# A change to a kernel

A Trainium2 kernel in raw Bass. Each change is traced through the code before it is run; then its result is given, and at the end why.

## The inputs

From the reference program:

~~~python
D_MODEL = 1024
BATCH = 1
SEQ = 128
DEPTH = 1
DEC_BATCH = 1
DEC_SEQ = 512
PAST_LEN = 256
GRID_W = 64
RET_HEADS = 4
RET_KD = D_MODEL // 8
RET_VD = D_MODEL // 4
RET_CHUNK = 128
DIFF_HEADS = 8
DIFF_HD = D_MODEL // 16
Q_BLOCK = 128
ROPE_BASE = 10000.0
N_GROUPS = 4
EXPERTS_PER_GROUP = 8
N_EXPERTS = N_GROUPS * EXPERTS_PER_GROUP
EXPERT_TOP_K = 2
EXPERT_FF = D_MODEL // 4
NORM_EPS = 1e-6
RET_QK_W = RET_HEADS * RET_KD
RET_V_W = RET_HEADS * RET_VD
DIFF_QK_W = DIFF_HEADS * 2 * DIFF_HD
DIFF_V_W = DIFF_HEADS * 2 * DIFF_HD
IN_WIDTHS = (RET_QK_W, RET_QK_W, RET_V_W, RET_V_W, DIFF_QK_W, DIFF_QK_W, DIFF_V_W, D_MODEL, D_MODEL)
IN_SPLITS = tuple(sum(IN_WIDTHS[:i + 1]) for i in range(len(IN_WIDTHS) - 1))
IN_W = sum(IN_WIDTHS)
kernel_name = 'hybrid_retention_diffattn_hmoe_diffusion_step'
F32 = jnp.float32
~~~

The reference program's inputs, by name, type and shape:

~~~text
x_prompt: float32 [1, 128, 1024]
x_sample: float32 [1, 512, 1024]
cache_diff_k: float32 [1, 1, 256, 8, 2, 64]
cache_diff_v: float32 [1, 1, 256, 8, 128]
state_ret_fwd: float32 [1, 1, 4, 128, 256]
state_ret_bwd: float32 [1, 1, 4, 128, 256]
c: float32 [1, 1024]
c_ctx: float32 [1024]
w_ada: float32 [1, 1024, 6144]
b_ada: float32 [1, 6144]
norm1_g: float32 [1, 1024]
norm2_g: float32 [1, 1024]
w_in: float32 [1, 1024, 8192]
ret_decay_fwd: float32 [1, 4]
ret_decay_bwd: float32 [1, 4]
ret_norm_g: float32 [1, 1024]
diff_lambda_q1: float32 [1, 64]
diff_lambda_k1: float32 [1, 64]
diff_lambda_q2: float32 [1, 64]
diff_lambda_k2: float32 [1, 64]
diff_subln_g: float32 [1, 128]
w_ret_o: float32 [1, 1024, 1024]
w_diff_o: float32 [1, 1024, 1024]
w_o: float32 [1, 1024, 1024]
router_group_w: float32 [1, 1024, 4]
router_group_b: float32 [1, 4]
router_expert_w: float32 [1, 1024, 32]
router_expert_b: float32 [1, 32]
moe_w_gate: float32 [1, 32, 1024, 256]
moe_w_up: float32 [1, 32, 1024, 256]
moe_w_down: float32 [1, 32, 256, 1024]
final_norm_g: float32 [1024]
~~~

## The kernel

This version passes the check below. Parts that the changes do not touch are left out, as marked.

~~~python
from contextlib import ExitStack
import numpy as np
import concourse.bass as bass
from concourse import mybir
F32 = mybir.dt.float32
F32R = mybir.dt.float32r
I32 = mybir.dt.int32
U32 = mybir.dt.uint32
ALU = mybir.AluOpType
ACT = mybir.ActivationFunctionType
AXX = mybir.AxisListType.X
P = 128
D = 1024
KC = D // P
NT = 5
PT = NT - 1
# ... lines 17 to 19 left out
AH, DH = 8, 64
CTX = 256
KEYS = 512 + CTX
GRP, EPG, NE, FF = 4, 8, 32, 256
BLK = 64
PAIRS = NE // 2
OVER = 20
SLOTS = (NE + OVER) * BLK
NPAIR = (NE + OVER) // 2
EPS = 1e-6
BIG = 1e30
def host_constants():
# ... lines 32 to 35 left out
    parts["ident"] = np.eye(P, dtype=np.float32)
# ... lines 37 to 49 left out
    parts = {k: parts[k] for k in ("rel_f", "rel_b", "on_f", "on_b", "pos_f", "pos_b", "ident", "kpos", "cos", "sin")}
# ... lines 51 to 56 left out
    r["before"] = (i[:, None] < i[None, :]) * 1.0
    r["ones"] = np.ones((P, P))
# ... lines 59 to 73 left out
def build(nc, a, o, coff, roff, nconst, nroute):
    ctx = ExitStack()
    with ctx:
# ... lines 77 to 85 left out
        arena = sb("arena", [P, 198 * KB])
# ... lines 87 to 93 left out
        setup_n = coff["ident"][0]
# ... lines 95 to 136 left out
        x1 = tiles(0, NT, D)
# ... lines 138 to 140 left out
        h2T = at(142, KC * NT * P).rearrange("p (k t) -> p k t", k=KC)
        scale2, shift2 = tiles(162, 2, D), tiles(170, 2, D)
        h2, square2 = tiles(130, 2, D), at(138, D)
        route = at(118, nroute)
        R = lambda k: route[:, roff[k][0]:roff[k][1]]
        rw = at(124, KC * 36).rearrange("p (k n) -> p k n", k=KC)
        rb = at(125.5, 36)
        n2_row = at(126, D)
# ... lines 149 to 157 left out
        fin_t = tiles(28, 2, D)
        scr_at = [178]
        def scratch(n):
            v = at(scr_at[0], n)
            scr_at[0] += -(-n // 8) / 32
            return v
        logits = scratch(NT * 36).rearrange("p (t n) -> p t n", t=NT)
        g_max, g_idx, g_sum, p_top = [scratch(NT) for _ in range(4)]
        g_eq, g_hot, g_diff = [scratch(NT * GRP).rearrange("p (t n) -> p t n", t=NT) for _ in range(3)]
        e_m, e_eq = [scratch(NT * NE).rearrange("p (t n) -> p t n", t=NT) for _ in range(2)]
        hot = scratch(2 * NT * NE).rearrange("p (k t n) -> p k t n", k=2, t=NT)
        e_max, e_idx = scratch(2 * NT).rearrange("p (k t) -> p k t", k=2), scratch(2 * NT).rearrange("p (k t) -> p k t", k=2)
        e_x, e_den = scratch(NT), scratch(NT)
# ... lines 171 to 177 stand in the diff
        cmp_p = scratch(2 * NT * (NPAIR - 1)).rearrange("p (x m) -> p x m", m=NPAIR - 1)
        hot_all = scratch(2 * NT * P)
        hot_pos = hot_all.rearrange("p (x n) -> p x n", n=P)
        low_p = hot_all[:, 0:NE * NE].rearrange("p (e f) -> p e f", e=NE)
        val_pair = scratch(2 * NT * NPAIR).rearrange("p (x n) -> p x n", n=NPAIR)
        ov_cmp = scratch(OVER * NE).rearrange("p (j e) -> p j e", j=OVER)
        ov_f, n_ov_f = scratch(OVER), scratch(1)
        assert scr_at[0] <= 198, scr_at[0]
        row_idx = sb("row_idx", [P, NPAIR], U32)
        idx_now = sb("idx_now", [P, 1], U32)
        y_idx = sb("y_idx", [P, 2 * NT], U32)
        w_tok = sb("w_tok", [P, 2, NT])
        ov_exp, n_ov = sb("ov_exp", [P, OVER], I32), sb("n_ov", [P, 1], I32)
        ssq, msq, rstd = sb("ssq", [P, NT]), sb("msq", [P, NT]), sb("rstd", [P, NT])
# ... lines 192 to 208 left out
        B = lambda i: ps[:, i, :]
        psf = ps[:].rearrange("p b n -> p (b n)")
        score = [psf[:, 2 * N512:2 * N512 + KEYS], psf[:, 2 * N512 + KEYS:2 * N512 + 2 * KEYS]]
        h2_dram = nc.dram_tensor("h2_rows", [NT * P, D], F32).ap()
# ... lines 213 to 219 left out
        WHOLE = ["wr0", "wr1", "wd0", "wd1", "wo0", "wo1"]
# ... lines 221 to 231 left out
        plan = []
        dense = []
        def put_dense(*item):
            plan.append(("dense", len(dense)))
            dense.append(item)
        def emit(item):
            if item[0] == "cv":
                plan.append(item)
            else:
                put_dense(*item)
        def unit(s, hh):
            out = []
            i = unit_at[(s, hh)]
            for t in range(NT):
                out.append(("mm", s, t, hh))
                if t == 2 and i + 1 < N_SPLIT:
                    out.append(("cv", i + 1))
# ... lines 249 to 251 left out
        plan.append(("cv", 0))
        for t in range(2):
            for half in range(2):
                put_dense("T4", "h", t, half)
        ada_k = [(r, k) for r in (1, 2) for k in range(KC)]
        n = 0
        for item in [x for s in ("rq", "rk", "rv0", "rv1") for x in section(s)]:
# ... lines 259 to 261 left out
            if item[1] == "rq" and item[3] == 0 and item[2] + 2 < NT:
                for half in range(2):
                    put_dense("T4", "h", item[2] + 2, half)
            n += 1
            if n % 2 == 0 and ada_k:
                plan.append(("ada",) + ada_k.pop(0))
# ... lines 268 to 282 left out
        for item in [x for s in ("dq0", "dk0", "dv0") for x in section(s)]:
            emit(item)
            if item[0] != "cv":
                if n % 2:
                    plan.extend(gaps.get(n // 2, []))
                n += 1
        plan.append(("ret_end",))
        for s, hh, half in (("rg0", 0, None), ("rg0", 1, None), ("rg1", 0, 0), ("rg1", 1, 1)):
            for item in unit(s, hh):
                emit(item)
                if half is not None and item[0] == "mm" and item[2]:
                    put_dense("T4", "o", item[2] - 1, half)
            if half is not None:
                put_dense("T4", "o", PT, half)
        def prep(h, i):
            put_dense("T4", "prep", h, i)
        steps = [(h, t) for h in range(AH) for t in range(NT)]
        def attention(half, work):
            for i in range(3):
                prep(4 * half, i)
            mine = [s for s in range(len(steps)) if steps[s][0] // 4 == half]
            extra = {4 * half + h: [(4 * half + h + 1, i) for i in range(3)] for h in range(3)}
            share = [work[len(work) * j // len(mine):len(work) * (j + 1) // len(mine)] for j in range(len(mine))]
            for j, s in enumerate(mine):
                h, t = steps[s]
                plan.append(("S", s))
# ... lines 309 to 312 left out
                plan.append(("AT", s))
                if j:
                    plan.append(("PV", s - 1))
            plan.append(("PV", mine[-1]))
        attention(0, [x for s in ("gr0", "gr1", "gd0", "gd1") for x in section(s)])
        for s in ["dq1", "dk1", "dv1"]:
            for item in section(s):
                emit(item)
        attention(1, [x for s in ("wr0", "wr1") for x in section(s)])
        plan.append(("att_end",))
        for s in ("wd0", "wd1"):
            for t in range(NT):
                if s == "wd0":
                    put_dense("T4", "od", t, 0)
                    put_dense("T4", "od", t, 1)
                put_dense("mm", s, t, None)
# ... lines 329 to 337 stand in the diff
            if kind == "T4":
                return "A" if what == "prep" or n % 2 == 0 else "D"
            return "D" if what[:2] in ("rg", "wr", "wd", "wo") else "A"
        count = {"A": 0, "D": 0}
        freed = []
        for n in range(len(dense)):
            e = final_engine(n)
            count[e] += 1
            freed.append((e, count[e]))
        rope_at = {}
        for item in dense:
            if item[0] == "mm" and item[1][:2] in ("dq", "dk") and item[2] < PT and item[3] == 1:
                rope_at[item[1:3]] = len(rope_at) + 1
        gate_at = {}
        for item in dense:
# ... lines 353 to 355 left out
        for item in dense:
# ... lines 357 to 359 left out
        unit_end = {n: unit_at[(item[1], item[3])] for n, item in enumerate(dense) if item[0] == "mm" and item[2] == PT}
# ... lines 361 to 366 left out
        for e in plan:
# ... lines 368 to 383 left out
        pe_dense, freed_a, freed_d = sem("pe_dense"), sem("freed_a"), sem("freed_d")
# ... lines 385 to 389 left out
        pe_scores, max_ready, exp_done, mixed_ready = sem("pe_scores"), sem("max_ready"), sem("exp_done"), sem("mixed_ready")
# ... lines 391 to 393 left out
        pe_at, at_read, pe_pv, pv_read = sem("pe_at"), sem("at_read"), sem("pe_pv"), sem("pv_read")
        od_scaled, x1_ready = sem("od_scaled"), sem("x1_ready")
        st_mod, st_ret, st_kv = sem("st_mod"), sem("st_ret"), [sem("st_kv0"), sem("st_kv1")]
        st_fill = sem("st_fill")
        st_h2 = [sem("st_h2_0"), sem("st_h2_1")]
        ld_x1, ld_g1, ld_route, ld_row2 = sem("ld_x1"), sem("ld_g1"), sem("ld_route"), sem("ld_row2")
        st_sq2, pool2, h2_ready, pe_h2, h2_read, pe_logits = (sem(x) for x in
            ("st_sq2", "pool2", "h2_ready", "pe_h2", "h2_read", "pe_logits"))
        route_d, route_a, pe_rank, pe_table, idx_ready = (sem(x) for x in
            ("route_d", "route_a", "pe_rank", "pe_table", "idx_ready"))
# ... lines 404 to 410 left out
        (ov_free, ov_idx, ov_x, ov_w, ov_xt, ov_xr, ov_gu, ov_tanh, ov_half, ov_act, ov_aT, ov_ar, ov_dn, ov_ya,
         ov_yd, ov_st, ov_over) = (sem("ov_" + x) for x in ("free", "idx", "x", "w", "xt", "xr", "gu", "tanh", "half",
                                   "act", "aT", "ar", "dn", "ya", "yd", "st", "over"))
# ... lines 414 to 418 left out
        def wait_freed(eng, n):
            e, v = freed[n]
            eng.wait_ge(freed_a if e == "A" else freed_d, v)
# ... lines 422 to 424 left out
        def _(sp):
# ... lines 426 to 474 left out
            def fill_out():
                for i in range(OVER * BLK // (NT * P)):
                    r0 = NE * BLK + i * NT * P
# ... lines 478 to 491 left out
            def gate_out(n):
                _, s, t, hh = dense[n]
                v = spill_at[dense[n][1:]]
# ... lines 495 to 505 left out
            def residual():
# ... lines 507 to 510 left out
                for t in range(NT):
                    src = a["x_prompt"][0] if t == PT else a["x_sample"][0][t * P:(t + 1) * P, :]
                    sp.dma_start(x1[:, t, :], src).then_inc(ld_x1, 16)
# ... lines 514 to 520 left out
            def load_expert(e, slot):
                load_gate_up(e, slot)
                load_down(e, slot)
            for e in plan:
                if e[0] == "ada":
                    i = e[1] * KC + e[2]
                    if i + 2 < 3 * KC:
                        load_ada(i + 2)
                    if i == 3 * KC - 1:
                        mod_out()
                elif e[0] == "U" and e[1] in (3, 4) and e[2] == 1:
                    state_out_dma(e[1] - 3)
                elif e[0] == "ret_end":
                    sp.wait_ge(pe_rt, NT)
# ... lines 535 to 540 stand in the diff
                elif e[0] == "att_end":
                    residual()
                    load_expert(0, 0)
                    load_expert(1, 1)
                elif e[0] == "dense":
                    n = e[1]
                    item = dense[n]
                    if item[1][:2] in ("gr", "gd"):
                        gate_out(n)
                    if n in unit_end:
                        i = unit_end[n]
                        if i + 2 < len(UNITS):
                            load_w(i + 2)
                        if item[1][:2] == "dk" and item[3] == 1:
# ... lines 555 to 562 left out
                        sp.wait_ge(pe_dense, n + 1)
                        load_gates(1, gd_t, ld_gd)
                    elif n == last_of["wd1"]:
                        sp.wait_ge(pe_dense, n + 1)
                        sp.dma_start(route, a["route"]).then_inc(ld_route, 16)
                        sp.dma_start(rw[:, :, 0:GRP], a["router_group_w"][0].rearrange("(k p) n -> p k n", p=P)).then_inc(ld_route, 16)
                        sp.dma_start(rw[:, :, GRP:36], a["router_expert_w"][0].rearrange("(k p) n -> p k n", p=P)).then_inc(ld_route, 16)
                        sp.dma_start(rb[:, 0:GRP], a["router_group_b"][0].partition_broadcast(P)).then_inc(ld_route, 16)
                        sp.dma_start(rb[:, GRP:36], a["router_expert_b"][0].partition_broadcast(P)).then_inc(ld_route, 16)
                        sp.dma_start(n2_row, a["norm2_g"][0].partition_broadcast(P)).then_inc(ld_route, 16)
                    elif item == ("T4", "m", PT, 1):
                        sp.wait_ge(pe_dense, n + 1)
                        for i in range(2):
                            sp.dma_start(scale2[:, i, :], mod_dram[i, 4 * D:5 * D].partition_broadcast(P)).then_inc(ld_row2, 16)
# ... lines 577 to 585 stand in the diff
            load_expert(3, 3)
            for i in range(2):
                sp.dma_start(g2_rows[:, i, :], mod_dram[i, 5 * D:6 * D].partition_broadcast(P)).then_inc(ld_fin, 16)
            sp.dma_start(fin_row, a["final_norm_g"].partition_broadcast(P)).then_inc(ld_fin, 16)
            def pair_io(p, par, load):
                if load:
                    sp.wait_ge(pe_gu, p + 1)
                    for i in range(2):
                        load_gate_up(2 * p + 4 + i, 2 * par + i)
                    sp.wait_ge(pe_dn, p + 1)
                    for i in range(2):
                        load_down(2 * p + 4 + i, 2 * par + i)
                sp.wait_ge(y_a, p + 1)
                sp.wait_ge(y_d, p + 1)
# ... lines 600 to 608 left out
            with sp.Fori(0, OVER // 2) as j:
                with sp.If(n_over > 2 * j):
                    sp.wait_ge(ov_free, j + 1)
                    for i in range(2):
                        e = sp.value_load(ov_exp[0:1, bass.ds(2 * j + i, 1)], min_val=0, max_val=NE - 1)
# ... lines 614 to 634 left out
        def _(pe):
            ident = C("ident")
            pe.wait_ge(ld_const, 32)
            pe.wait_ge(dve_set, 1)
            pe.transpose(B(7)[:, 0:41], rows[0:41, :], ident[0:41, 0:41]).then_inc(pe_set, 1)
# ... lines 640 to 650 left out
            def mod_columns(r):
# ... lines 652 to 654 left out
                for m in range(4):
                    mm = pe.transpose(B(2)[:, m * P:(m + 1) * P], mod_rows[:, r, m * P:(m + 1) * P], ident)
# ... lines 657 to 660 left out
            def dense_item(n):
                item = dense[n]
# ... lines 663 to 665 left out
                if item[0] == "mm":
                    _, s, t, hh = item
# ... lines 668 to 687 left out
                else:
                    _, what, t, half = item
# ... lines 690 to 717 left out
                    for k in range(4):
                        mm = pe.transpose(out[:, k * P:(k + 1) * P], src[k], ident)
                mm.then_inc(pe_dense, 1)
            def update(e):
                _, u, half, b = e
                dirn, t = UPDATES[u]
                ub, sc = order[e]
                pe.wait_ge(u_keys, u + 1)
                if ub:
                    pe.wait_ge(u_read, ub)
                if b == 4 and sc:
                    pe.wait_ge(sc_masked, sc)
                for i in range(2):
                    h = 2 * half + i
# ... lines 732 to 741 stand in the diff
                        mod_columns(e[1])
                elif e[0] == "U":
                    update(e)
                elif e[0] == "RT":
                    t = e[1]
                    if n_rt:
                        pe.wait_ge(rt_read, n_rt)
                    if n_rt == 0:
                        pe.wait_ge(mod_cols, 3)
                    for h in range(RH):
                        pe.transpose(B(2)[:, h * P:(h + 1) * P], rq[:, t, h * P:(h + 1) * P], ident)
                    for h in range(RH):
                        mm = pe.transpose(B(3)[:, h * P:(h + 1) * P], rk[:, t, h * P:(h + 1) * P], ident)
                    mm.then_inc(pe_rt, 1)
                    n_rt += 1
                elif e[0] == "SC":
# ... lines 758 to 762 left out
                    for h in range(RH):
                        mm = pe.matmul(B(4)[:, h * P:(h + 1) * P], rkT[:, h * P:(h + 1) * P], rqT[:, h * P:(h + 1) * P],
                                       start=(h == 0), stop=(h == RH - 1), skip_group_check=True)
                    mm.then_inc(pe_sc, 1)
                elif e[0] == "O":
# ... lines 768 to 776 left out
                    for h in range(RH):
                        out = B(5 + h // 2)[:, (h % 2) * RV:(h % 2 + 1) * RV]
                        mm = pe.matmul(out, sm[:, h * P:(h + 1) * P], rv[:, t, h * RV:(h + 1) * RV],
                                       start=(h % 2 == 0), stop=(t == PT and h % 2 == 1), skip_group_check=True)
                        if t != PT:
                            pe.matmul(out, qf[:, h * P:(h + 1) * P], state_f[:, h * RV:(h + 1) * RV],
                                      start=False, stop=False, skip_group_check=True)
                            mm = pe.matmul(out, qb[:, h * P:(h + 1) * P], states_b[:, t, h * RV:(h + 1) * RV],
                                           start=False, stop=(h % 2 == 1), skip_group_check=True)
                    mm.then_inc(pe_o, 1)
                elif e[0] == "S":
                    s = e[1]
                    h, t = steps[s]
# ... lines 790 to 797 left out
                    for c in range(2):
# ... lines 799 to 802 left out
                        for lo, hi in spans:
                            keys = kT[h % 2][:, lo:hi] if t < PT else kT[h % 2][:, KEYS:KEYS + P]
                            mm = pe.matmul(score[c][:, lo:hi], q, keys, start=True, stop=True, skip_group_check=True)
                    mm.then_inc(pe_scores, 1)
                elif e[0] == "AT":
                    s = e[1]
                    h, t = steps[s]
                    pe.wait_ge(mixed_ready, s + 1)
                    if s:
                        pe.wait_ge(at_read, s)
                    else:
                        pe.wait_ge(o_read, NT)
                    for k in range(6 if t < PT else 1):
                        mm = pe.transpose(B(5 + k // 4)[:, (k % 4) * P:(k % 4 + 1) * P], mixed[:, k * P:(k + 1) * P], ident)
                    mm.then_inc(pe_at, 1)
                elif e[0] == "PV":
                    s = e[1]
                    h, t = steps[s]
                    c0 = P * (h % 4)
                    pe.wait_ge(at_read, s + 1)
                    if s:
                        pe.wait_ge(pv_read, s)
                    else:
                        pe.wait_ge(u_read, 2 * len(UPDATES))
                    if t == 0:
                        wait_freed(pe, where[("mm", f"dv{h // 4}", PT)])
                    if t == PT:
                        mm = pe.matmul(B(7)[:, 0:P], mixedT[s % 2][:, 0:P], dv[:, PT, c0:c0 + P], start=True, stop=True)
                    else:
                        for k in range(6):
# ... lines 833 to 865 stand in the diff
            mm.then_inc(pe_table, 1)
            def gathered(slot):
                for k in range(KC):
                    mm = pe.transpose(B(k // 4)[:, (k % 4) * P:(k % 4 + 1) * P], xg[:, slot, k * P:(k + 1) * P], ident)
                return mm
            def gate_up(slot, e0, bank_at):
                for k in range(KC):
                    for i in range(2):
                        mm = pe.matmul(B(bank_at)[BLK * i:BLK * (i + 1), :], xgT[slot][:, k, BLK * i:BLK * (i + 1)],
                                       w_gu[e0 + i][:, k, :, :].rearrange("p g f -> p (g f)"), start=(k == 0), stop=(k == KC - 1))
                return mm
            def hidden(slot):
                for k in range(2):
                    mm = pe.transpose(B(4)[:, k * P:(k + 1) * P], act_a[:, slot, k * P:(k + 1) * P], ident)
# ... lines 880 to 935 left out
        def _(act):
            chain = [0]
            def link(ins):
                chain[0] += 1
                ins.then_inc(act_chain, 1)
                act.wait_ge(act_chain, chain[0])
            act.wait_ge(ld_small, 16 * 16)
            act.activation(rows_t[0:16, :], rows[0:16, :], ACT.Tanh, scale=0.5).then_inc(act_set, 1)
            for t in range(NT):
# ... lines 945 to 948 left out
                act.activation(square_t, xn[:, t, :], ACT.Square, accum_out=ssq[:, t:t + 1]).then_inc(ssq_ready, 1)
# ... lines 950 to 966 left out
            def dense_item(n):
                item = dense[n]
                src = B(n % 2)
                if item[0] == "T4":
                    if freed[n][0] != "A":
                        return
                    _, what, t, half = item
                    act.wait_ge(pe_dense, n + 1)
                    if what == "prep":
                        h, i = t, half
                        if i == 0:
                            if h < 2:
                                act.wait_ge(dve_set, 8)
                            act.copy(qz[h % 2][0:DH, 0, :], src[0:DH, :])
                            ins = act.copy(qz[h % 2][DH:P, 1, :], src[DH:P, :])
                        elif i == 1:
                            ins = act.copy(kT[h % 2][:, 0:512], src)
                        else:
                            act.copy(kT[h % 2][:, 512:KEYS + P], src[:, 0:3 * P])
                            act.copy(qzp[h % 2][0:DH, 0, :], src[0:DH, 3 * P:4 * P])
                            ins = act.copy(qzp[h % 2][DH:P, 1, :], src[DH:P, 3 * P:4 * P])
# ... lines 988 to 1009 left out
                _, s, t, hh = item
# ... lines 1011 to 1033 left out
                    if s[2] == "1" and t == PT:
                        act.wait_ge(st_kv[0], 16 * 2)
                if s == "dq0" and t == 0:
                    act.wait_ge(dve_set, 6)
                dst = {"rq": rq, "rk": rk, "rv": rv, "dq": dq, "dk": dk, "dv": dv}[kind]
                c0 = N256 * hh + (N512 * int(s[2]) if kind == "rv" else 0)
                free(act.copy(dst[:, t, c0:c0 + N256], src), n)
            def high_part(n):
                _, _, t, half = dense[n]
                wait_freed(act, n)
                act.copy(h_hi[:, 4 * half:4 * half + 4, t * P:(t + 1) * P],
                         h_full[:, 4 * half:4 * half + 4, t * P:(t + 1) * P]).then_inc(h_rounded, 1)
            for e in plan:
                if e[0] == "dense":
# ... lines 1048 to 1053 stand in the diff
                    act.copy(w_hi[i % 2][:], w_raw[i % 2]).then_inc(w_rounded, 1)
                elif e[0] == "RT":
                    i = RET.index(e[1])
                    act.wait_ge(pe_rt, i + 1)
                    if i == 0:
                        act.wait_ge(mod_cols, 3)
                        act.wait_ge(st_mod, 16 * 8)
                    else:
                        act.wait_ge(pe_sc, i)
                        if i > 1:
                            act.wait_ge(q_scaled, i - 1)
                    act.copy(rqT, B(2))
                    act.copy(rkT, B(3)).then_inc(rt_read, 1)
                elif e[0] == "O":
                    i = RET.index(e[1])
                    act.wait_ge(pe_o, i + 1)
                    act.copy(ret[:, e[1], 0:N512], B(5))
                    act.copy(ret[:, e[1], N512:D], B(6)).then_inc(o_read, 1)
                elif e[0] == "S":
                    s = e[1]
                    h, t = steps[s]
                    n = KEYS if t < PT else P
                    act.wait_ge(max_ready, s + 1)
                    if s:
                        act.wait_ge(mixed_ready, s)
                    for c in range(2):
                        act.activation(probs[:, c, 0:n], score[c][:, 0:n], ACT.Exp, bias=neg_mx[:, s % 2, c:c + 1],
                                       scale=DH ** -0.5, accum_out=den[:, s % 2, c:c + 1]).then_inc(exp_done, 1)
                elif e[0] == "AT":
                    s = e[1]
                    act.wait_ge(pe_at, s + 1)
                    if steps[s][1] < PT:
                        act.copy(mixedT[s % 2][:, 0:N512], B(5))
                        act.copy(mixedT[s % 2][:, N512:KEYS], B(6)[:, 0:CTX]).then_inc(at_read, 1)
                    else:
                        act.copy(mixedT[s % 2][:, 0:P], B(5)[:, 0:P]).then_inc(at_read, 1)
                elif e[0] == "PV":
                    s = e[1]
                    h, t = steps[s]
                    act.wait_ge(pe_pv, s + 1)
                    if s == 0:
                        act.wait_ge(pe_o, NT)
# ... lines 1096 to 1111 stand in the diff
            act.activation(e_x, e_x, ACT.Exp).then_inc(route_a, 1)
            def pair(p, par):
                act.wait_ge(pe_xt, p + 1)
                for i in range(2):
                    ins = act.copy(xgT[par][:, 4 * i:4 * i + 4, :], B(i).rearrange("p (k n) -> p k n", k=4))
                ins.then_inc(xt_read, 1)
            def pair_gate(p, par):
                act.wait_ge(pe_gu, p + 1)
                act.activation(act_t[:, par, :], B(2 + par)[:, 0:FF], ACT.Tanh, scale=0.5).then_inc(gu_tanh, 1)
            def pair_hidden(p, par):
                act.wait_ge(pe_aT, p + 1)
                act.copy(act_aT[par], B(4)[:, 0:2 * P].rearrange("p (k n) -> p k n", k=2)).then_inc(aT_read, 1)
            def pair_rows(p, par, turn, first=False):
                act.wait_ge(pe_dn, p + 1)
                if not first:
                    act.wait_ge(st_y[par], 16 * turn)
                act.copy(y_out[:, par, 0:N512], B(5)).then_inc(y_a, 1)
# ... lines 1129 to 1146 left out
            with act.Fori(0, OVER // 2) as j:
                with act.If(n_over > 2 * j):
                    act.wait_ge(ov_xt, j + 1)
                    for i in range(2):
                        ins = act.copy(xgT[0][:, 4 * i:4 * i + 4, :], B(i).rearrange("p (k n) -> p k n", k=4))
# ... lines 1152 to 1155 left out
                    act.copy(act_aT[0], B(4)[:, 0:2 * P].rearrange("p (k n) -> p k n", k=2)).then_inc(ov_ar, 1)
                    act.wait_ge(ov_dn, j + 1)
                    act.copy(y_out[:, 0, 0:N512], B(5)).then_inc(ov_ya, 1)
                with act.Else():
                    act.nop()
            for t in range(NT):
                act.wait_ge(y_used, t + 1)
                act.activation(y1[:, t % 2, :], x1[:, t, :], ACT.Square, accum_out=ssq[:, t:t + 1]).then_inc(fin_sq, 1)
        @block.vector
        def _(dve):
            chain = [0]
            def link(ins):
                chain[0] += 1
                ins.then_inc(dve_chain, 1)
                dve.wait_ge(dve_chain, chain[0])
# ... lines 1171 to 1197 left out
            for t in range(NT):
                dve.tensor_scalar(xn[:, t, :], xn[:, t, :], rstd[:, t:t + 1], None, ALU.mult).then_inc(xn_ready, 1)
# ... lines 1200 to 1220 left out
            def dense_item(n):
                item = dense[n]
                src = B(n % 2)
                if item[0] == "T4":
                    if freed[n][0] != "D":
                        return
                    _, what, t, half = item
# ... lines 1228 to 1247 left out
                _, s, t, hh = item
# ... lines 1249 to 1292 left out
                elif kind == "wo":
                    dve.wait_ge(pe_dense, n + 1)
                    dve.wait_ge(ld_x1, 16 * NT)
                    dve.wait_ge(ld_g1, 32)
                    m = merge_t[:, n % 2, :]
                    if n_out[0]:
                        dve.wait_ge(x1_ready, n_out[0])
                    n_out[0] += 1
                    free(dve.tensor_tensor(m, src, g1_rows[:, 1 if t == PT else 0, c0:c0 + N512], ALU.mult), n)
                    wait_freed(dve, n)
                    dve.tensor_tensor(x1[:, t, c0:c0 + N512], x1[:, t, c0:c0 + N512], m, ALU.add).then_inc(x1_ready, 1)
            def low_part(n):
                _, _, t, half = dense[n]
# ... lines 1306 to 1317 stand in the diff
                    dve.tensor_tensor(w_lo[i % 2][:], w_raw[i % 2], w_hi[i % 2][:].bitcast(F32), ALU.subtract).then_inc(w_split, 1)
                elif e[0] == "ada":
                    if e[2] == KC - 1:
                        ada_rows_out(e[1])
                elif e[0] == "U":
                    _, u, half, b = e
                    dirn, t = UPDATES[u]
                    n_read += 1
                    dve.wait_ge(pe_u, n_read)
                    if n_read == 1:
                        dve.wait_ge(ld_state, 32)
                    if t == PT:
                        i = 0 if dirn == "f" else 1
# ... lines 1331 to 1378 left out
                elif e[0] == "S":
                    s = e[1]
                    h, t = steps[s]
# ... lines 1382 to 1384 left out
                    link(dve.tensor_reduce(mx[:, 1:2], score[1][:, 0:n], AXX, ALU.max))
                    dve.tensor_scalar(neg_mx[:, s % 2, :], mx[:], -DH ** -0.5, None, ALU.mult).then_inc(max_ready, 1)
                    dve.wait_ge(exp_done, 2 * s + 2)
                    if s >= 2:
                        dve.wait_ge(pv_read, s - 1)
                    link(dve.reciprocal(rden[:, s % 2, :], den[:, s % 2, :]))
                    link(dve.scalar_tensor_tensor(out=coef[:, s % 2:s % 2 + 1], in0=rden[:, s % 2, 1:2], scalar=neg_lam[:],
                                                  in1=den[:, s % 2, 0:1], op0=ALU.mult, op1=ALU.mult))
                    if s:
                        dve.wait_ge(pe_at, s)
                    if t < PT:
                        dve.scalar_tensor_tensor(out=mixed, in0=probs[:, 1, :], scalar=coef[:, s % 2:s % 2 + 1],
                                                 in1=probs[:, 0, :], op0=ALU.mult, op1=ALU.add).then_inc(mixed_ready, 1)
# ... lines 1398 to 1417 stand in the diff
                return ap.unsqueeze(2).to_broadcast([P, ap.shape[1], n])
# ... lines 1419 to 1425 stand in the diff
            link(dve.tensor_reduce(g_max, lgrp, AXX, ALU.max))
            dve.tensor_tensor(g_diff, lgrp, over_last(g_max, GRP), ALU.subtract).then_inc(route_d, 1)
            def first_hit(eq, values, top, idx, onehot, ramp_n):
                n = ramp_n
                rr = R("ramp32")[:, 0:n].unsqueeze(1).to_broadcast([P, NT, n])
                link(dve.tensor_tensor(eq, values, over_last(top, n), ALU.is_equal))
                link(dve.scalar_tensor_tensor(out=eq, in0=eq, scalar=-100.0, in1=rr, op0=ALU.mult, op1=ALU.add))
                link(dve.tensor_reduce(idx, eq, AXX, ALU.min))
                link(dve.tensor_scalar(idx, idx, 100.0, None, ALU.add))
                link(dve.tensor_tensor(onehot, rr, over_last(idx, n), ALU.is_equal))
            first_hit(g_eq, lgrp, g_max, g_idx, g_hot, GRP)
            link(dve.tensor_scalar(g_hot, g_hot, BIG, BIG, ALU.mult, ALU.subtract))
            link(dve.tensor_tensor(e_m.rearrange("p t (g e) -> p t g e", g=GRP), logits[:, :, GRP:36].rearrange("p t (g e) -> p t g e", g=GRP),
                                   g_hot.unsqueeze(3).to_broadcast([P, NT, GRP, EPG]), ALU.add))
            for k in range(2):
                link(dve.tensor_reduce(e_max[:, k, :], e_m, AXX, ALU.max))
                first_hit(e_eq, e_m, e_max[:, k, :], e_idx[:, k, :], hot[:, k, :, :], NE)
                if k == 0:
                    link(dve.scalar_tensor_tensor(out=e_m, in0=hot[:, 0, :, :], scalar=-2 * BIG, in1=e_m, op0=ALU.mult, op1=ALU.add))
            dve.tensor_tensor(e_x, e_max[:, 1, :], e_max[:, 0, :], ALU.subtract).then_inc(route_d, 1)
            dve.tensor_tensor(e_any, hot[:, 0, :, :], hot[:, 1, :, :], ALU.add).then_inc(route_d, 1)
            dve.wait_ge(route_a, 2)
            link(dve.tensor_reduce(g_sum, g_diff, AXX, ALU.add))
            link(dve.tensor_scalar(e_den, e_x, 1.0, None, ALU.add))
# ... lines 1450 to 1458 stand in the diff
            link(dve.tensor_reduce(over_at, low_p, AXX, ALU.add))
            link(dve.tensor_tensor(over_end, over_at, over, ALU.add))
            def pick(dst, table):
                for k in range(2):
                    ins = dve.tensor_tensor(prod[:, k, :, :], hot[:, k, :, :], table, ALU.mult)
                link(ins)
                link(dve.tensor_reduce(dst.rearrange("p (k t) -> p k t", k=2), prod, AXX, ALU.add))
            pick(rk_s, rank_m)
            pick(ob_s, over_at.unsqueeze(1).to_broadcast([P, NT, NE]))
            link(dve.tensor_tensor(cmp_r, over_last(rk_s, 9), ramp("x64", 2 * NT), ALU.is_ge))
            link(dve.tensor_reduce(qq, cmp_r, AXX, ALU.add))
            link(dve.tensor_scalar(has, qq, 1.0, None, ALU.min))
            ei = e_idx.rearrange("p k t -> p (k t)")
            link(dve.tensor_tensor(ob_s, ob_s, qq, ALU.add))
            link(dve.tensor_tensor(ob_s, ob_s, ei, ALU.subtract))
            link(dve.scalar_tensor_tensor(out=ob_s, in0=ob_s, scalar=NE - 1.0, in1=has, op0=ALU.add, op1=ALU.mult))
# ... lines 1475 to 1483 left out
            for k in range(2):
                ins = dve.tensor_tensor(val_pair[:, k * NT:(k + 1) * NT, :], val_pair[:, k * NT:(k + 1) * NT, :],
                                        over_last(R("token"), NPAIR), ALU.mult)
            ins.then_inc(route_d, 1)
            link(dve.tensor_tensor(ov_cmp, ramp_row(over_end, OVER), over_last(R("ramp20"), NE), ALU.is_le))
            link(dve.tensor_reduce(ov_f, ov_cmp, AXX, ALU.add))
            link(dve.tensor_scalar(ov_f, ov_f, NE - 1.0, None, ALU.min))
            link(dve.tensor_copy(ov_exp[:], ov_f))
            link(dve.tensor_copy(n_ov[:], over_end[:, NE - 1:NE]))
# ... lines 1493 to 1528 left out
            def last(t):
# ... lines 1530 to 1532 left out
                dve.scalar_tensor_tensor(out=fin_t[:, t % 2, :], in0=x1[:, t, :], scalar=rstd[:, t:t + 1], in1=fin_row,
                                         op0=ALU.mult, op1=ALU.mult).then_inc(fin_ready, 1)
            dve.wait_ge(ld_fin, 16 * 3)
            for t in range(NT):
# ... lines 1537 to 1542 left out
                dve.tensor_tensor(x1[:, t, :], x1[:, t, :], acc, ALU.add).then_inc(y_used, 1)
# ... lines 1544 to 1548 left out
        def _(pool):
            chain = [0]
            def link(ins):
                chain[0] += 1
                ins.then_inc(pool_chain, 1)
                pool.wait_ge(pool_chain, chain[0])
            pool.wait_ge(ssq_ready, NT)
            link(pool.tensor_scalar(msq[:], ssq[:], 1.0 / D, EPS, ALU.mult, ALU.add))
            pool.wait_ge(dve_set, 1)
            pool.tensor_tensor(rstd[:], msq[:], neg_half[:, 0:NT], ALU.pow).then_inc(rstd_ready, 1)
# ... lines 1559 to 1571 left out
            for e in plan:
# ... lines 1573 to 1591 left out
                elif e[0] == "att_end":
                    pool.wait_ge(pv_read, len(steps))
# ... lines 1594 to 1599 left out
            def inverse_root(t, done):
                link(pool.tensor_scalar(msq[:, t:t + 1], ssq[:, t:t + 1], 1.0 / D, EPS, ALU.mult, ALU.add))
                pool.tensor_tensor(rstd[:, t:t + 1], msq[:, t:t + 1], neg_half[:, 0:1], ALU.pow).then_inc(done, 1)
            for t in range(NT):
                pool.wait_ge(st_sq2, t + 1)
                inverse_root(t, pool2)
            pool.wait_ge(idx_ready, 1)
            pool.wait_ge(st_h2[0], 16 * 3)
            pool.wait_ge(st_h2[1], 16 * 2)
            for p in range(PAIRS):
                if p >= 2:
                    pool.wait_ge(pe_xt, p - 1)
                pool.indirect_dma_start(xg[:, p % 2, :], None, h2_dram, bass.IndirectOffsetOnAxis(ap=row_idx[:, p:p + 1], axis=0)).then_inc(ld_xg[p % 2], 16)
# ... lines 1613 to 1615 left out
            with pool.Fori(0, OVER // 2) as j:
                with pool.If(n_over > 2 * j):
                    pool.wait_ge(ov_idx, j + 1)
                    pool.sem_inc(ov_take, 1)
                    pool.indirect_dma_start(xg[:, 0, :], None, h2_dram, bass.IndirectOffsetOnAxis(ap=idx_now[:], axis=0)).then_inc(ov_x, 16)
# ... lines 1621 to 1641 left out
def kernel(**inputs):
# ... lines 1643 to 1652 left out
    return tuple(r.results[0][n] for n, _ in _OUTS)
~~~

## The check

Each version is built for the chip and then run in the instruction-level simulator with its race detector on. The run must end, and the outputs must be finite and agree with the reference within bounds. A version can fail by a data race, a semaphore race, a deadlock, NaN or inf, wrong values, a read of memory that it has not written, or a refusal by the build. The simulator fills memory that was never written with NaN and refuses most reads of bytes that still belong to an earlier tile. The race detector takes semaphore waits and drains, with what follows from them, as order. Queue order serves between TensorE's matmuls and transposes, except in the row-tile case below; on another engine it does not order a compute instruction's write after an earlier compute instruction's read, whatever the distance. It also counts as data races, when nothing orders them, two engines on one PSUM bank and 32-partition quadrant, reads included; two matmuls from different row tiles of one tiling mode into one bank and quadrant; and two Pool instructions in which different Q7 cores both read or both write the same 16 partitions, the cores being counted from each operand's start partition. A wait on an engine's compute instruction covers its earlier compute instructions. Most reads of SBUF or PSUM bytes last written under another tensor's name are refused, padding included.

## Change 1, to the kernel above

~~~diff
--- before.py
+++ after.py
@@ -171,7 +171,7 @@
         e_any = scratch(NT * NE).rearrange("p (t n) -> p t n", t=NT)
         rank_m = scratch(NT * NE).rearrange("p (t n) -> p t n", t=NT)
         prod = scratch(2 * NT * NE).rearrange("p (k t n) -> p k t n", k=2, t=NT)
-        cnt, over, over_at, over_end = [scratch(NE) for _ in range(4)]
+        cnt_a, cnt_b, over, over_at, over_end = [scratch(NE) for _ in range(5)]
         cmp9 = scratch(NE * 9).rearrange("p (e m) -> p e m", m=9)
         cmp_r = scratch(2 * NT * 9).rearrange("p (x m) -> p x m", m=9)
         rk_s, ob_s, qq, slot, pair_i, pos_i, has = [scratch(2 * NT) for _ in range(7)]
@@ -329,9 +329,15 @@
         for t in range(NT):
             put_dense("T4", "m", t, 0)
             put_dense("T4", "m", t, 1)
-        for s in ("wo0", "wo1"):
-            for t in range(NT):
-                put_dense("mm", s, t, None)
+        put_dense("mm", "wo0", 0, None)
+        for t in range(NT):
+            if t + 1 < NT:
+                put_dense("mm", "wo0", t + 1, None)
+            put_dense("mm", "wo1", t, None)
+            plan.append(("N", t))
+            if t:
+                plan.append(("R", t - 1))
+        plan.append(("R", NT - 1))
         where = {(item[:3] if item[0] == "mm" else item): n for n, item in enumerate(dense)}
         def final_engine(n):
             kind, what = dense[n][0], dense[n][1]
@@ -535,6 +541,10 @@
                     sp.wait_ge(u_keys, len(UPDATES))
                     load_ctx(0)
                     fill_out()
+                elif e[0] == "N":
+                    t = e[1]
+                    sp.wait_ge(h2_ready, t + 1)
+                    sp.dma_start(h2_dram[t * P:(t + 1) * P, :], h2[:, t % 2, :]).then_inc(st_h2[t % 2], 16)
                 elif e == ("PV", 19):
                     sp.wait_ge(pe_pv, 20)
                     load_ctx(1)
@@ -577,9 +587,6 @@
                             sp.dma_start(shift2[:, i, :], mod_dram[i, 3 * D:4 * D].partition_broadcast(P)).then_inc(ld_row2, 16)
             sp.wait_ge(pe_dense, last_of["wo1"] + 1)
             load_expert(2, 2)
-            for t in range(NT):
-                sp.wait_ge(h2_ready, t + 1)
-                sp.dma_start(h2_dram[t * P:(t + 1) * P, :], h2[:, t % 2, :]).then_inc(st_h2[t % 2], 16)
             sp.wait_ge(idx_ready, 1)
             sp.wait_ge(st_h2[0], 16 * 3)
             sp.wait_ge(st_h2[1], 16 * 2)
@@ -732,10 +739,29 @@
                     mm = pe.matmul(B(b)[:, i * RV:(i + 1) * RV], ks[:, u % 2, h * P:(h + 1) * P],
                                    rv[:, t, h * RV:(h + 1) * RV], start=(i == 0), stop=(i == 1), skip_group_check=True)
                 mm.then_inc(pe_u, 1)
+            def logits_of(t):
+                pe.wait_ge(h2_ready, t + 1)
+                if t:
+                    pe.wait_ge(h2_read, t)
+                else:
+                    pe.wait_ge(at_read, len(steps))
+                for k in range(KC):
+                    mm = pe.transpose(B(5 + k // 4)[:, (k % 4) * P:(k % 4 + 1) * P], h2[:, t % 2, k * P:(k + 1) * P], ident)
+                mm.then_inc(pe_h2, 1)
+                if t == 0:
+                    pe.wait_ge(ld_route, 16 * 6)
+                    pe.wait_ge(mixed_ready, len(steps))
+                pe.wait_ge(h2_read, t + 1)
+                for k in range(KC):
+                    mm = pe.matmul(B(2)[:, t * 36:(t + 1) * 36], h2T[:, k, t * P:(t + 1) * P], rw[:, k, :],
+                                   start=(k == 0), stop=(k == KC - 1), skip_group_check=True)
+                mm.then_inc(pe_logits, 1)
             n_rt = n_sc = n_o = 0
             for e in plan:
                 if e[0] == "dense":
                     dense_item(e[1])
+                elif e[0] == "R":
+                    logits_of(e[1])
                 elif e[0] == "ada":
                     ada(e[1], e[2])
                     if e[2] == KC - 1:
@@ -833,33 +859,9 @@
                             v = dv[:, k, c0:c0 + P] if k < 4 else ctx_v[:, k - 4, c0:c0 + P]
                             mm = pe.matmul(B(7)[:, 0:P], mixedT[s % 2][:, k * P:(k + 1) * P], v, start=(k == 0), stop=(k == 5))
                     mm.then_inc(pe_pv, 1)
-            for t in range(NT):
-                pe.wait_ge(h2_ready, t + 1)
-                if t == 0:
-                    wait_freed(pe, len(dense) - 1)
-                    wait_freed(pe, len(dense) - 2)
-                else:
-                    pe.wait_ge(h2_read, t)
-                for k in range(KC):
-                    mm = pe.transpose(B(k // 4)[:, (k % 4) * P:(k % 4 + 1) * P], h2[:, t % 2, k * P:(k + 1) * P], ident)
-                mm.then_inc(pe_h2, 1)
-                if t == 0:
-                    pe.wait_ge(ld_route, 16 * 6)
-                pe.wait_ge(h2_read, t + 1)
-                if t == 0:
-                    pe.wait_ge(mixed_ready, len(steps))
-                for k in range(KC):
-                    mm = pe.matmul(B(2)[:, t * 36:(t + 1) * 36], h2T[:, k, t * P:(t + 1) * P], rw[:, k, :],
-                                   start=(k == 0), stop=(k == KC - 1), skip_group_check=True)
-            mm.then_inc(pe_logits, 1)
             pe.wait_ge(route_d, 3)
-            for t in range(NT):
-                for u in range(t + 1):
-                    pe.matmul(B(3)[:, t * NE:(t + 1) * NE], R("before") if u == t else R("ones"), e_any[:, u, :],
-                              start=(u == 0), stop=(u == t), skip_group_check=True)
-            for u in range(NT):
-                mm = pe.matmul(B(4)[:, 0:NE], R("ones"), e_any[:, u, :], start=(u == 0), stop=(u == NT - 1))
-            mm.then_inc(pe_rank, 1)
+            pe.matmul(B(3)[:, 0:NT * NE], R("before"), e_any.rearrange("p t n -> p (t n)"), start=True, stop=True)
+            pe.matmul(B(4)[:, 0:NT * NE], R("ones"), e_any.rearrange("p t n -> p (t n)"), start=True, stop=True).then_inc(pe_rank, 1)
             pe.wait_ge(route_d, 4)
             for x in range(2 * NT):
                 mm = pe.matmul(B(5)[:, 0:NPAIR], hot_pos[:, x, :], val_pair[:, x, :], start=(x == 0), stop=(x == 2 * NT - 1))
@@ -1048,6 +1050,18 @@
                     dense_item(e[1])
                     if dense[e[1]][:2] == ("T4", "h"):
                         high_part(e[1])
+                elif e[0] == "N":
+                    t = e[1]
+                    act.wait_ge(x1_ready, min(2 * t + 3, 2 * NT))
+                    if t:
+                        act.wait_ge(st_sq2, t)
+                    act.activation(square2, x1[:, t, :], ACT.Square, accum_out=ssq[:, t:t + 1]).then_inc(st_sq2, 1)
+                elif e[0] == "R":
+                    t = e[1]
+                    act.wait_ge(pe_h2, t + 1)
+                    for i in range(2):
+                        ins = act.copy(h2T[:, 4 * i:4 * i + 4, t * P:(t + 1) * P], B(5 + i).rearrange("p (k n) -> p k n", k=4))
+                    ins.then_inc(h2_read, 1)
                 elif e[0] == "cv":
                     i = e[1]
                     act.wait_ge(ld_w[i % 2], 16 * (i // 2 + 1))
@@ -1096,16 +1110,6 @@
                     scale_copy(od[:, t, h * P:(h + 1) * P], B(7)[:, 0:P], rden[:, s % 2, 0:1])
                     act.activation(B(7)[:, P:2 * P], B(7)[:, 0:P], ACT.Square, scale=rden[:, s % 2, 0:1],
                                    accum_out=od_ss[:, t, h:h + 1]).then_inc(pv_read, 1)
-            for t in range(NT):
-                act.wait_ge(x1_ready, NT + t + 1)
-                if t:
-                    act.wait_ge(st_sq2, t)
-                act.activation(square2, x1[:, t, :], ACT.Square, accum_out=ssq[:, t:t + 1]).then_inc(st_sq2, 1)
-            for t in range(NT):
-                act.wait_ge(pe_h2, t + 1)
-                for i in range(2):
-                    ins = act.copy(h2T[:, 4 * i:4 * i + 4, t * P:(t + 1) * P], B(i).rearrange("p (k n) -> p k n", k=4))
-                ins.then_inc(h2_read, 1)
             act.wait_ge(route_d, 1)
             act.activation(g_diff, g_diff, ACT.Exp).then_inc(route_a, 1)
             act.wait_ge(route_d, 2)
@@ -1306,12 +1310,30 @@
                 dve.wait_ge(h_rounded, 2 * t + half + 1)
                 at_ = (slice(None), slice(4 * half, 4 * half + 4), slice(t * P, (t + 1) * P))
                 dve.tensor_tensor(h_lo[at_], h_full[at_], h_hi[at_].bitcast(F32), ALU.subtract).then_inc(h_split, 1)
+            def router_input(t):
+                if t == 0:
+                    dve.wait_ge(ld_route, 16 * 6)
+                    dve.wait_ge(ld_row2, 16 * 4)
+                    for i in range(2):
+                        ins = dve.scalar_tensor_tensor(out=scale2[:, i, :], in0=scale2[:, i, :], scalar=1.0, in1=n2_row,
+                                                       op0=ALU.add, op1=ALU.mult)
+                    link(ins)
+                i = 1 if t == PT else 0
+                dve.wait_ge(pool2, t + 1)
+                if t >= 2:
+                    dve.wait_ge(pe_h2, t - 1)
+                    dve.wait_ge(st_h2[t % 2], 16 * (t // 2))
+                link(dve.scalar_tensor_tensor(out=h2[:, t % 2, :], in0=x1[:, t, :], scalar=rstd[:, t:t + 1], in1=scale2[:, i, :],
+                                              op0=ALU.mult, op1=ALU.mult))
+                dve.tensor_tensor(h2[:, t % 2, :], h2[:, t % 2, :], shift2[:, i, :], ALU.add).then_inc(h2_ready, 1)
             n_read = 0
             for e in plan:
                 if e[0] == "dense":
                     dense_item(e[1])
                     if dense[e[1]][:2] == ("T4", "h"):
                         low_part(e[1])
+                elif e[0] == "N":
+                    router_input(e[1])
                 elif e[0] == "cv":
                     i = e[1]
                     dve.wait_ge(w_rounded, i + 1)
@@ -1398,20 +1420,6 @@
                     else:
                         dve.scalar_tensor_tensor(out=mixed[:, 0:P], in0=probs[:, 1, 0:P], scalar=coef[:, s % 2:s % 2 + 1],
                                                  in1=probs[:, 0, 0:P], op0=ALU.mult, op1=ALU.add).then_inc(mixed_ready, 1)
-            dve.wait_ge(ld_route, 16 * 6)
-            dve.wait_ge(ld_row2, 16 * 4)
-            for i in range(2):
-                ins = dve.scalar_tensor_tensor(out=scale2[:, i, :], in0=scale2[:, i, :], scalar=1.0, in1=n2_row, op0=ALU.add, op1=ALU.mult)
-            link(ins)
-            for t in range(NT):
-                i = 1 if t == PT else 0
-                dve.wait_ge(pool2, t + 1)
-                if t >= 2:
-                    dve.wait_ge(pe_h2, t - 1)
-                    dve.wait_ge(st_h2[t % 2], 16 * (t // 2))
-                link(dve.scalar_tensor_tensor(out=h2[:, t % 2, :], in0=x1[:, t, :], scalar=rstd[:, t:t + 1], in1=scale2[:, i, :],
-                                              op0=ALU.mult, op1=ALU.mult))
-                dve.tensor_tensor(h2[:, t % 2, :], h2[:, t % 2, :], shift2[:, i, :], ALU.add).then_inc(h2_ready, 1)
             def ramp_row(ap, lead=NE):
                 return ap.unsqueeze(1).to_broadcast([P, lead, ap.shape[1]])
             def over_last(ap, n):
@@ -1419,7 +1427,7 @@
             def ramp(name, lead):
                 r = R(name)
                 return r.unsqueeze(1).to_broadcast([P, lead, r.shape[1]])
-            dve.wait_ge(pe_logits, 1)
+            dve.wait_ge(pe_logits, NT)
             link(dve.tensor_tensor(logits, B(2)[:, 0:NT * 36].rearrange("p (t n) -> p t n", t=NT),
                                    rb.unsqueeze(1).to_broadcast([P, NT, 36]), ALU.add))
             lgrp = logits[:, :, 0:GRP]
@@ -1450,9 +1458,14 @@
             link(dve.tensor_tensor(e_den, e_den, g_sum, ALU.mult))
             link(dve.reciprocal(w_tok[:, 0, :], e_den))
             link(dve.tensor_tensor(w_tok[:, 1, :], w_tok[:, 0, :], e_x, ALU.mult))
+            cnt, cnt_next = cnt_a, cnt_b
             dve.wait_ge(pe_rank, 1)
             link(dve.tensor_copy(rank_m.rearrange("p t n -> p (t n)"), B(3)[:, 0:NT * NE]))
             link(dve.tensor_copy(cnt, B(4)[:, 0:NE]))
+            for t in range(1, NT):
+                dve.tensor_tensor(rank_m[:, t, :], rank_m[:, t, :], cnt, ALU.add)
+                link(dve.tensor_tensor(cnt_next, cnt, B(4)[:, t * NE:(t + 1) * NE], ALU.add))
+                cnt, cnt_next = cnt_next, cnt
             link(dve.tensor_tensor(cmp9, over_last(cnt, 9), ramp("x64", NE), ALU.is_gt))
             link(dve.tensor_reduce(over, cmp9, AXX, ALU.add))
             link(dve.tensor_tensor(low_p, ramp_row(over), R("lower").rearrange("p (e f) -> p e f", e=NE), ALU.mult))
~~~

### Trace

1. The hunks in order.
 - Scratch: `cnt` becomes `cnt_a, cnt_b`, one more 32-element buffer.
 - Plan: wo0 and wo1 interleave, with new events ("N", t) and ("R", t).
 - SP: the h2 stores move to "N" (h2_ready, st_h2), and the tail loop goes.
 - PE: `logits_of(t)` on "R" transposes into B(5), B(6) instead of B(0), B(1); logits go to B(2); pe_logits now counts each t. The tail loop goes. Rank becomes two 160-column matmuls into B(3), B(4).
 - ACT: Square moves to "N", the h2T copies to "R".
 - DVE: `router_input` on "N"; wait pe_logits NT; running counts by cnt_a/cnt_b.

2. Scratch, in 32-byte units: logits 23, four small 4, g_eq..g_diff 9, e_m/e_eq 40, hot 40, e_max/e_idx 4, e_x/e_den 2, e_any 20, rank_m 20, prod 40, counts 5*4 = 20, cmp9 36, cmp_r 12, seven vectors 14, cmp_p 32, hot_all 160, val_pair 33, ov_cmp 80, ov_f 3, n_ov_f 1. The sum is 593, or 18,976 bytes. The area from 178 to 198 KiB holds 20,480 bytes, so the assert passes.

3. Plan by hand. Dense items: wo0.0, wo0.1, wo1.0, N0, wo0.2, wo1.1, N1, R0, wo0.3, wo1.2, N2, R1, wo0.4, wo1.3, N3, R2, wo1.4, N4, R3, R4. x1_ready after each dense item runs 1 to 10, and wo1.t is number 3, 5, 7, 9, 10. ACT waits `min(2 * t + 3, 2 * NT)`, which gives 3, 5, 7, 9, 10. Both halves of x1[:, t] are written at each.

4. Are both wo weights resident while the sections interleave? `unit_end` at a unit's PT item loads unit i + 2, so with wo0, wo1 as the units after wd0, wd1, both loads are issued before wo0 starts. The lines of load_w and of PE's weight waits are left out. wo0 and wo1 would then have opposite parity, consistent with the two-slot load.

5. Is there a circular wait? N0: DVE has finished wo1.0 (x1_ready 3), ACT squares, st_sq2 1, Pool gives pool2 1 (its loop follows its plan loop, which has no printed "N" or "R" case), and DVE gives h2_ready 1. PE meanwhile may run wo0.2 and wo1.1, needing only banks freed by wo0.1 and wo1.0, which DVE did before N0. R0 on PE then needs h2_ready 1, already behind DVE. ACT takes N1 before R0; N1 needs x1_ready 5, from wo1.1, which PE issued before R0. No circle there.

6. Middle trip: N2 on DVE waits pe_h2 >= 1 and st_h2[0] >= 16. pe_h2 1 is R0, which stands before wo0.3 on PE; the store is SP's N0, waiting only h2_ready 1. PE's R0 also needs ACT's h2_read 1, after N1 on ACT. Last trip: N4 waits pe_h2 >= 3 (R2, before wo1.4) and st_h2[0] >= 32 (SP's N2). ACT's N4 waits x1_ready 10, and ACT's R2 stands before it. R3 and R4 need h2_ready 4 and 5. The chain ends.

7. SP: the new "N" blocks it on h2_ready, while the loads used by N0 and R0 (ld_route at last wd1, ld_row2 at T4 "m" PT 1) are issued earlier in plan order. load_expert(2, 2) is merely later. st_h2 totals are 48 and 32, as both consumers wait. Each second increment on a parity follows DVE's wait for the previous 16, so no wait can be met by a mixture.

8. PSUM, B(5)/B(6): the last users were attention transposes, read by ACT with at_read. `pe.wait_ge(at_read, len(steps))` covers all 40 readers. Later tiles wait h2_read t. B(2) held scores; `mixed_ready` 40 follows exp_done and DVE's max, so its readers are done, those of banks 3 and 4 too. Interleaved wo outputs use only B(n % 2), away from 2, 5 and 6.

9. Does start=True at t = 1 harm logits of t = 0 in B(2)? The Trainium skill's PSUM page says the flag clears written-bits over the bank, not data. Group 0 has finished accumulating, so its columns survive. DVE reads B(2) only at pe_logits 5.

10. Removed waits: PE lost wait_freed on the last two dense items. The pair phase writes B(0), B(1) later. PE has by then waited h2_ready 5, which DVE raises after wo1.4's freeing read; a wait on that instruction covers the earlier ones. The first h2 transpose no longer touches those banks at all.

11. SBUF ordering of moved accesses. DVE reads x1[:, t] after pool2, which descends from x1_ready. square2 is rewritten after ACT waits st_sq2 t. DVE writes other x1 tiles while ACT squares tile t: disjoint. h2 slots are rewritten after both PE's read (pe_h2 t-1) and the store. rstd and ssq columns are per tile. merge_t[:, n % 2] is rewritten after x1_ready of the preceding item.

12. Aliasing: h2 (130–138), square2 (138–142) and h2T (142–162) are now written while wo matmuls still read their transposed input and weights. The addresses of those stand in left-out lines. Printed evidence is partial: the earlier version already squared into 138–142 at x1_ready 6, with wo1 unfinished, and load_expert(2, 2) waits for the last wo1 matmul, so its area probably holds some of those operands, while that load already ran beside h2 and h2T. No printed line shows an overlap; none excludes one.

13. Rank: B(3) gets 160 columns, `before` times each tile's e_any, that is, within-tile counts; B(4) gets per-tile totals. Both are under 512 fp32 columns. The flattened e_any is contiguous. DVE: cnt = total 0; t = 1 adds it to rank tile 1, cnt_b = totals 0 and 1; t = 4 adds totals 0–3, and cnt ends as all five. This equals the old sums in small integers. cnt ends in cnt_a after four swaps.

14. Hazards in that loop: at t = 2 cnt_a is overwritten, read at t = 1 by the unlinked rank add. The linked add behind it has been waited for, which covers it. Each add has at most one PSUM input, as the PSUM page requires. PE writes bank 4 again only past route_d 4, which DVE raises after these reads.

15. The weighing: waits, counts, banks and arithmetic hold on the printed lines. The riskiest new access is ACT's and DVE's early writing of h2 and h2T beside running wo matmuls. Tile ordering is closed by `min(2 * t + 3, 2 * NT)` and the pe_h2/st_h2 waits, but the areas' distance from the wo operands is unseen. A pass is expected; a data race there would be the likeliest failure.

Verdict before the run: it passes the check (chance of passing: 76 in 100).

### Result

The version passed the check.

## Why change 1 passed

A near version failed with a data race:

~~~text
RaceCondition: Single-core race (core 0)
WRITE(arena) without proper synchronization with prior op READ(arena) which is Activation instruction #592, but this WRITE is only synchronized with Activation instructions through #591.
Prior Instruction I-8042 : ACT Activation wait:S[x1_ready]>=2 out=[dt.float32@arena_set+35328:[[50688, 128], [1, 1024]], dt.float32@ssq_set:[[5, 128], [1, 1]]] in=[dt.float32@arena_set:[[50688, 128], [1, 1024]], 0, 1, 0] func=ActivationFunctionType.Square  update:S[st_sq2]++1
[cut]
~~~

From that version to this one:

~~~diff
--- before.py
+++ after.py
@@ -1053,5 +1053,5 @@
                 elif e[0] == "N":
                     t = e[1]
-                    act.wait_ge(x1_ready, 2 * t + 2)
+                    act.wait_ge(x1_ready, min(2 * t + 3, 2 * NT))
                     if t:
                         act.wait_ge(st_sq2, t)
~~~

The riskiest place is the Square of tile t, which now runs while other wo items still add into `x1`. It reads all 1024 columns of `x1[:, t, :]`, and these are complete only after wo1.t. In the interleaved plan the `x1_ready` increments run wo0.0 (1), wo0.1 (2), wo1.0 (3), wo0.2 (4), wo1.1 (5), wo0.3 (6), wo1.2 (7), wo0.4 (8), wo1.3 (9), wo1.4 (10). So the tiles are whole at 3, 5, 7, 9 and 10, which is exactly what `min(2 * t + 3, 2 * NT)` gives.

The near version waited `2 * t + 2`, one short for t = 0 to 3 and right only for t = 4. Its message shows the Square of tile 0 (`x1_ready`>=2, 1024 columns from arena offset 0) as the prior read, and a write that waits only through the Activation instruction before it. The writer is not named. It is likely wo1.0's add, `dve.tensor_tensor(x1[:, t, c0:c0 + N512], ...)`, on the second half of tile 0.

The deciding rule comes from the code and the message: the count waited for must include the last writer of the tile in the new order.

On a chip. No chip run of this version is shown, and a pass in the simulator leaves that open.

The trace in hindsight. Step 3 decided it: it numbered the ten dense items and matched 3, 5, 7, 9, 10 against the ACT wait, the very line in which the near version differs. Steps 4 and 12 rested partly on left-out lines (weight loading, and the addresses of the wo operands) and said so. The pass settles step 12's doubt for the simulated run: no overlap of `h2`, `square2` or `h2T` with running wo operands was reported. It likewise shows no deadlock, as steps 5 and 6 traced.

To carry over. When a change reorders the producers behind a counting semaphore, renumber every increment in the new order and check that each wait covers the last writer of all the bytes its instruction reads, for the first, middle and last trip.
